# A change to a kernel

A Trainium2 kernel in Tile. Each change is traced through the code before it is run; then its result is given, and at the end why.

## The inputs

From the reference program:

~~~python
D_MODEL = 1024
BATCH = 1
SEQ = 128
DEPTH = 1
DEC_BATCH = 1
DEC_SEQ = 1024
PAST_LEN = 128
GRID_W = 64
MIX_WIDTH = D_MODEL
ATT_WIDTH = MIX_WIDTH // 2
SSM_WIDTH = MIX_WIDTH - ATT_WIDTH
HEAD_DIM = 64
N_ATT_HEADS = ATT_WIDTH // (2 * HEAD_DIM)
SSM_GROUP = 16
N_SSM_GROUPS = SSM_WIDTH // SSM_GROUP
SSM_STATE = 64
IN_WIDTH = 3 * ATT_WIDTH + SSM_WIDTH
D_FF = -(-8 * D_MODEL // (3 * 256)) * 256
N_MOD = 6
Q_BLOCK = 128
ROPE_BASE = 10000.0
NORM_EPS = 1e-6
kernel_name = "hybrid_diffattn_s5_prefix_dit_step"
~~~

The reference program's inputs, by name, type and shape:

~~~text
x_prompt: float32 [1, 128, 1024]
x_sample: float32 [1, 1024, 1024]
cache_k: float32 [1, 1, 128, 8, 64]
cache_v: float32 [1, 1, 128, 4, 128]
state_ssm_re: float32 [1, 1, 2, 32, 64]
state_ssm_im: float32 [1, 1, 2, 32, 64]
c: float32 [1, 1024]
c_ctx: float32 [1024]
w_mod: float32 [1, 1024, 6144]
b_mod: float32 [1, 6144]
norm_g: float32 [1, 4, 1024]
w_in: float32 [1, 1024, 2048]
lam_params: float32 [1, 4, 64]
subln_g: float32 [1, 128]
ssm_lambda_re: float32 [1, 2, 32, 64]
ssm_lambda_im: float32 [1, 2, 32, 64]
ssm_log_step: float32 [1, 2, 32]
ssm_b_re: float32 [1, 2, 32, 64, 16]
ssm_b_im: float32 [1, 2, 32, 64, 16]
ssm_c_re: float32 [1, 2, 32, 16, 64]
ssm_c_im: float32 [1, 2, 32, 16, 64]
ssm_d: float32 [1, 2, 512]
w_glu: float32 [1, 512, 512]
b_glu: float32 [1, 512]
w_o: float32 [1, 1024, 1024]
w_ffn_in: float32 [1, 1024, 5632]
w_ffn_out: float32 [1, 2816, 1024]
~~~

## The kernel

This version passes the check below. Parts that the changes do not touch are left out, as marked.

~~~python
import math
from contextlib import ExitStack
import numpy as np
import concourse.bass as bass
import concourse.tile as tile
from concourse import mybir
from concourse.masks import make_identity
from concourse._compat import with_exitstack
F32 = mybir.dt.float32
F32R = mybir.dt.float32r
BF16 = mybir.dt.bfloat16
I32 = mybir.dt.int32
# ... lines 13 to 16 left out
P = 128
D = 1024
# ... lines 19 to 23 left out
GC = 16
# ... lines 25 to 34 left out
NT = 9
NTOK = NT * P
NQ = NG // 4
NW = 256
EPS = 1e-6
LAM_INIT = 0.8 - 0.6
NKEY = NTOK
KC = 384
NB = 288
# ... lines 44 to 59 left out
):
    nc = tc.nc
    V, A, G, PE, DMA = nc.vector, nc.scalar, nc.gpsimd, nc.tensor, nc.sync
    def pool(name, bufs=1, space=None, side=None):
# ... lines 64 to 86 left out
    q_s = [dr.tile([P, ATT], F32, name=f"q_s{t}") for t in range(NT)]
    k_s = [dr.tile([P, ATT], F32, name=f"k_s{t}") for t in range(NT)]
    v_s = [dr.tile([P, ATT], F32, name=f"v_s{t}") for t in range(NT)]
# ... lines 90 to 94 left out
    o_s = [dr.tile([P, 4, P], F32, name=f"o_s{t}") for t in range(NT)]
    x1_s = [dr.tile([P, D], F32, name=f"x1_s{t}") for t in range(NT)]
# ... lines 97 to 114 left out
        V.tensor_single_scalar(yi, v.bitcast(I32), 1, op=ALU.logical_shift_right)
# ... lines 116 to 128 left out
    def rsqrt1s(pl, cols):
        ts = []
        for ss, scale, tag in cols:
            v, y, f = [pl.tile([P, 1], F32, tag=tag + n, name=tag + n) for n in "vyf"]
            yi = pl.tile([P, 1], I32, tag=tag + "i", name=tag + "i")
            ts.append([v, y, f, yi, yi.bitcast(F32)])
        for (v, y, f, yi, cur), (ss, scale, tag) in zip(ts, cols):
# ... lines 136 to 219 left out
    A.activation(silc[:, :, 0:2].rearrange("p k m -> p m k"), cc, AF.Silu)
# ... lines 221 to 235 left out
    def split_win(c0, kp):
        raw = win_raw.pop((c0, kp))
        pl = p1c if (CHUNKS + [GLU]).index(c0) % 2 else pw1
        wh = pl.tile([P, 2, NW], F32R, tag="wh", bufs=4, name="wh")
        wl = pl.tile([P, 2, NW], F32R, tag="wl", bufs=4, name="wl")
        A.copy(wh, raw)
        V.tensor_sub(wl, raw, wh)
        win_w[c0, kp] = (wh, wl)
# ... lines 244 to 252 left out
    GLU = 2048
# ... lines 254 to 261 left out
    def win_split(n):
        for _ in range(n):
            if wpos["split"] < len(WSEQ):
# ... lines 265 to 268 left out
                later.append(lambda: win_load(max(0, wpos["split"] + 2 - wpos["load"])))
# ... lines 270 to 300 left out
    ss = p0.tile([P, NT], F32, name="ss")
# ... lines 302 to 304 left out
        A.activation(jx, xt[t], AF.Square, accum_out=ss[:, t:t + 1])
# ... lines 306 to 328 left out
    def h_part(gi, k, eng):
# ... lines 330 to 333 left out
        pt = h0p.pop((gi, k))
# ... lines 335 to 338 left out
        elif eng == "V":
# ... lines 340 to 396 left out
    def win_mm(c0, t, tag=None):
        ps = (ps0.tile([P, 512], F32, tag=tag, bufs=1, name="ps_in") if tag else
              ps1.tile([P, 512], F32, tag="mm", bufs=3, name="ps_in"))[:, 0:NW]
        (a, off), (b, _) = hh[t], hl[t]
        for k in range(KD):
            w = win_w[c0, k // 2]
            wh, wl = w[0][:, k % 2, :], w[1][:, k % 2, :]
            la, lb = a[k][:, off:off + P], b[k][:, off:off + P]
            PE.matmul(ps, la, wh, start=(k == 0), stop=False)
            PE.matmul(ps, la, wl, start=False, stop=False)
            PE.matmul(ps, lb, wh, start=False, stop=(k == KD - 1))
            yield ps
    def win_evac(c0, t, ps):
        if c0 >= 1536:
# ... lines 411 to 415 left out
            else:
                st = p1c.tile([P, NW], F32, tag="st", bufs=3, name="st")
                A.copy(st, ps)
                later.append(lambda: DMA.dma_start(u_c[:, cu:cu + NW], st))
# ... lines 420 to 442 left out
        later.append(store)
# ... lines 444 to 453 left out
    def mod_out(j):
        rows = mod_rows(psm0.pop(j))
# ... lines 456 to 459 left out
        for i, n in enumerate(("sh1", "sc1")):
# ... lines 461 to 468 left out
    def step0(mms, ks):
        for k in ks:
            for n, g in enumerate(mms):
# ... lines 472 to 479 left out
    for d, cols in enumerate(((0, NCH), (NCH - 1, NS - 1))):
# ... lines 481 to 522 left out
    A.activation(cs, tr, AF.Sin, scale=0.5)
# ... lines 524 to 572 left out
    r2, rl = th[:, 1, :], tl[:, 1, :]
    V.tensor_scalar(ta, r2, 12288.0, -12288.0, ALU.add, ALU.add)
    V.tensor_sub(tb, r2, ta)
# ... lines 576 to 602 left out
    for b0 in range(0, NQD, 8):
# ... lines 604 to 608 left out
        if b0 == 0:
            for i, o in enumerate((pw[:, 0, 1, :], pw[:, 1, 1, :], fre, fim)):
# ... lines 611 to 651 left out
    for r, src in enumerate((c_re, c_im)):
        DMA.dma_start(craw[:, :, r, :], src[0].rearrange("d g c p -> (d g) c p"))
    for r, src in enumerate((b_re, b_im)):
# ... lines 655 to 680 left out
    def evac0(mms, t):
        win_evac(CHUNKS[0], t, out0.pop(mms))
# ... lines 683 to 782 left out
    def after(f):
        later.append(lambda: later.append(f))
    def build(pb2, Q, d, st):
        def prod(dst, i1, i2, m0, nm):
            s = slice(4 * d, 4 * d + 4)
            v = [prm[:, Q, i, s, None, :].to_broadcast([P, 4, nm, GC]) for i in (i1, i2)]
            a = [apw[:, r, Q, s, m0:m0 + nm][:, :, :, None].to_broadcast([P, 4, nm, GC]) for r in (0, 1)]
            tmp = pb2.tile([P, 4, 9, GC], F32, tag="btmp", bufs=2, name="btmp")
            G.tensor_tensor(tmp[:, :, 0:nm], v[0], a[0], ALU.mult)
            V.tensor_mul(dst, v[1], a[1])
            V.tensor_add(dst, dst, tmp[:, :, 0:nm])
        sm = pb2.tile([P, 4, 8, GC], F32, tag="sm", bufs=2, name="sm")
        prod(sm, 0, 1, d, 8)
        o = pb2.tile([P, 4, 9, GC], F32, tag="out", bufs=5, name="out")
        prod(o, 2, 3, 0, 9)
        after(lambda: DMA.dma_start(mat_s[Q][:, d, 0:576], o.rearrange("p g m c -> p (g m c)")))
        st[d] = (o, sm)
    def build_pe(pb2, Q, d, st):
# ... lines 801 to 825 left out
        later.append(rest)
# ... lines 827 to 834 left out
    def ssm_pipe(sp, Q):
# ... lines 836 to 844 left out
        A.activation(f2, f0, AF.Identity, bias=magic)
# ... lines 846 to 856 left out
        A.activation(f2, f0, AF.Identity, bias=magic)
# ... lines 858 to 865 left out
        r0 = 32 * o
        for g4 in range(4):
            PE.transpose(puc[:, g4 * NCC:(g4 + 1) * NCC],
                         uc[r0:r0 + NCC, gi + g4].rearrange("p i c -> p (i c)"), ident[r0:r0 + NCC, r0:r0 + NCC])
# ... lines 870 to 879 left out
        def tmp(n):
            return sp.tile([P, 2, 2, NS], F32, tag=n, bufs=2, name=n)
        def rotate(x, d, s):
            tA, tB = tmp("tA"), tmp("tB")
# ... lines 884 to 887 left out
        def rot_in(d):
# ... lines 889 to 898 left out
            St = tmp("St")
# ... lines 900 to 911 left out
        def rot_out(d, St):
# ... lines 913 to 935 left out
            Hp.append(H)
# ... lines 937 to 972 left out
        later.append(store)
# ... lines 974 to 979 left out
        if Q % 2 == 1:
            pts = []
            for hf_ in range(2):
# ... lines 983 to 986 left out
                pts.append(pt)
            for hf_ in range(2):
                A.copy(zl_[o][:, hf_ * 512:(hf_ + 1) * 512], pts[hf_])
    def ssm_last(sp):
# ... lines 991 to 1000 left out
        for r, dst in enumerate((new_re, new_im)):
# ... lines 1002 to 1011 left out
    class Pipe:
        def __init__(self, makers, every):
            self.makers, self.every, self.live, self.n = list(makers), every, [], 0
        def step(self):
            if self.makers and self.n in self.every:
                self.live.append(self.makers.pop(0)())
            self.n += 1
            for n, g in enumerate(list(self.live)):
# ... lines 1020 to 1027 left out
    def mod_steps(pl):
# ... lines 1029 to 1035 left out
        for n, (s, k) in enumerate(mseq):
# ... lines 1037 to 1043 left out
            if k == 1:
                if s in (0, 3):
                    br = pl.tile([P, 2, NW], F32, tag="br", bufs=1, name="br")
                    for i, src in enumerate((b_mod[0:1, MSEC[s]:MSEC[s] + D], norm_g[0, 1 + s // 3 * 2:2 + s // 3 * 2, :])):
                        DMA.dma_start(br[:, i, :], bass.AP(tensor=src.tensor, offset=src.offset,
                                                           ap=[[NW, 4], [0, 32], [1, NW]]))
            if k == KD - 1:
# ... lines 1051 to 1053 left out
                if s in (0, 3):
                    def gates(s=s, br=br, rows=rows):
# ... lines 1056 to 1060 left out
                        later.append(store)
                    later.append(gates)
# ... lines 1063 to 1075 left out
    def kv_steps(ktp):
# ... lines 1077 to 1088 left out
        def split(n):
            if n >= len(seq):
                return
            kin = kins.pop(seq[n])
# ... lines 1093 to 1099 left out
        for n, t in enumerate(seq):
            split(n + 1)
            ks = kss.pop(n)
# ... lines 1103 to 1130 left out
    def glu_mm(pl, c, late=0):
        zh, zl = zsp.pop(c)
        n = min(KC, L_LAT - c * KC)
        for m in range(4):
            ps = ps_t("pg") if m >= 4 - late else ps1.tile([P, 512], F32, tag="mm", bufs=3, name="pg")
            for k in range(4):
                wh, wl = win_w[GLU, m // 2 * 2 + k // 2]
                msl = slice(m % 2 * P, m % 2 * P + P)
                PE.matmul(ps[:, :KC], wh[:, k % 2, msl], zh[:, k, :], start=(k == 0), stop=False)
                PE.matmul(ps[:, :KC], wh[:, k % 2, msl], zl[:, k, :], start=False, stop=False)
# ... lines 1141 to 1146 left out
            later.append(lambda g=g, m=m: DMA.dma_start(z2_s[c][:, m, :], g))
            yield
            if m:
                later.pop(0)()
        later.pop(0)()
    def front_side():
# ... lines 1153 to 1167 left out
        while later:
            later.pop(0)()
# ... lines 1170 to 1203 left out
    STEPS = [(c0, t) for c0 in CHUNKS[1:] for t in range(NT)]
    EVERY = (0, 2, 5, 7, 10, 12, 15, 18)
    for s, (c0, t) in enumerate(STEPS):
        ci = 1 + s // NT
# ... lines 1208 to 1234 left out
    def rsqrt_pool(pl, ss, n, scale, tag, bufs=1, split=False):
# ... lines 1236 to 1271 left out
    def q_trans(t, h):
        pt = ps_t("pq").bitcast(F32R)
        for m in range(2):
            for i, s in enumerate((tl_[t]["qh"], tl_[t]["ql"])):
# ... lines 1276 to 1280 left out
    def dims(t):
        return (NT, 3, KC, kvd["l"]) if t < CH else (1, 1, P, kvd["c"])
    def qk(i, m):
# ... lines 1284 to 1299 left out
        u["S"].append(S)
        V.tensor_reduce(u["mx"][:, m:m + 1], S[:, 0:nc3, 0:cw], mybir.AxisListType.XY, ALU.max, negate=True)
    def ex_(i, m):
# ... lines 1303 to 1308 left out
        u["p"].append(p)
# ... lines 1310 to 1330 left out
    def pv(i):
        t, h = units[i]
        nk = dims(t)[0]
        u = us.pop(i)
# ... lines 1335 to 1354 left out
    def o_store(t):
        d = tl_.pop(t)
# ... lines 1357 to 1388 left out
    def wo_mm(t):
        ps = psw.tile([P, 2, 512], F32, tag="mm", bufs=3, name="pso")
        mh, ml = ts_[t]["mh"], ts_[t]["ml"]
        for k in range(KD):
            for i, (l, r) in enumerate(((mh, woh), (mh, wol), (ml, woh))):
# ... lines 1394 to 1407 left out
    vt = vp.tile([P, NT, ATT], F32, name="vt")
# ... lines 1409 to 1453 left out
    for i in range(NH - 2, N):
# ... lines 1455 to 1489 left out
        if j < N:
# ... lines 1491 to 1496 left out
            if tj + 1 < NT:
                q_trans(order[tj + 1], h)
            if h == NH - 1 and tj + 2 < NT:
# ... lines 1500 to 1502 left out
            if h == NH - 1 and tj + 2 < NT:
# ... lines 1504 to 1521 left out
        if i >= NH:
# ... lines 1523 to 1533 left out
            if h == 0 and ti + 2 < NT:
# ... lines 1535 to 1537 left out
    def post_a(n, mid=None, pl=None, x1=None):
        t = order[n]
        d = ts_[t]
        pl = pl or pmx
        st = pl.tile([P, 1], F32, tag="st", bufs=2, name="st")
        d["x1"] = pl.tile([P, D], F32, tag="x1", bufs=2, name="x1") if x1 is None else x1
        A.activation(d["x1"], d["ps"], AF.Square, accum_out=st)
        r = rsqrt1(pl, st, 1.0 / D, "ra")
        if mid:
            mid()
        V.scalar_tensor_tensor(d["x1"], d["ps"], r, gg1[0 if t < CH else 1], ALU.mult, ALU.mult)
        V.tensor_add(d["x1"], d["x1"], d["xr"])
# ... lines 1550 to 1558 left out
    def post_t(n):
        d = ts_[order[n]]
        d["pt"] = []
        for h in range(2):
# ... lines 1563 to 1566 left out
            d["pt"].append(pt)
    def post_c(n):
        if "pt" not in ts_[order[n]]:
            post_t(n)
        d = ts_.pop(order[n])
        mi = 0 if order[n] < CH else 1
        for h in range(2):
            pt = d["pt"][h]
            for j in range(4):
                k = 4 * h + j
                c = n * P
                while c < (n + 1) * P:
                    e = min((n + 1) * P, (c // NB + 1) * NB)
                    q = c // NB
                    dst = quart[q % 2]["A%d%d" % (1 + q // 2, 1 + h)]
                    A.activation(dst[:, j, c - q * NB:e - q * NB], pt[:, j * P + c - n * P:j * P + e - n * P],
                                 AF.Identity, bias=mods["sh2"][:, mi, k:k + 1], scale=mods["sc2"][:, mi, k:k + 1])
                    c = e
# ... lines 1585 to 1589 left out
    o_norm(tp)
    ts_[order[0]]["xr"] = xr0
    post_a(0, None, pa, pa.tile([P, NKEY], F32, tag="p0", bufs=2, name="x1")[:, 0:D])
    second = wo_mm(order[1])
    for _ in range(4):
        next(second)
    o_store(tp)
    post_b(0, pa, pa.tile([P, NKEY], F32, tag="p1", bufs=1, name="xn")[:, 0:D])
    for _ in second:
        pass
    post_t(0)
    mx_split(order[2])
    mx_load(order[3])
    pa_es.close()
    vp_es.close()
    kvd["es"].close()
    rp_es, rp = pool("rp", side="right")
    w0_es, w0 = pool("w0", side="right")
    pm_es, pmx = pool("pmx", side="right")
    slots = {"r": rp}
    def slot(tag, shape=(P, 4, NB), dt=F32R):
        return slots[tag[0]].tile(list(shape), dt, tag=tag, bufs=1, name=tag)
    quart = [{n: slot(f"r{4 * b + i}", dt=F32) for i, n in enumerate(("A11", "A12", "A21", "A22"))} for b in range(2)]
    aop = {}
    def a_split(n, b, src, th, tl, eng=None):
        h, l = slot(th), slot(tl)
        A.copy(h, src)
        (eng or V).tensor_tensor(l, src, h, ALU.subtract)
        aop[n, b] = (h, l)
    SUMS = {"S3": ("A11", "A21", "A11"), "S1": ("A21", "A22", "A21"), "S2": ("A22", "A11", "A22"),
            "S4": ("A12", "A22", "A12")}
    def a_sum(b, which, eng):
        x, y, out = [quart[b][n] for n in SUMS[which]]
        eng.tensor_tensor(out, x, y, ALU.add if which == "S1" else ALU.subtract)
    def s_split(which, b, th, tl, eng=None):
        a_split(which, b, quart[b][SUMS[which][2]], th, tl, eng)
    def xr_load(n):
        xr = pmx.tile([P, D], F32, tag="xr", bufs=1, name="xr")
        DMA.dma_start(xr, x_rows(order[n]))
        ts_[order[n]]["xr"] = xr
    post_c(0)
    gg1[0] = pmx.tile([P, D], F32, tag="gg", bufs=1, name="gg")
    DMA.dma_start(gg1[0], gate_s[0][0:1, :].to_broadcast([P, D]))
    raw, wop = {}, {}
    wlp = {}
    wring = [("w0", i) for i in range(6)]
    wpool = {"w0": w0}
    wslot = {}
    def w_load(f):
        if f >= NF:
            return
        for i, kh in ((0, 0), (1, 0), (1, 1), (0, 1)):
            raw[f, i, kh] = wpool["w0" if f % 2 == 0 else "wl"].tile([P, 4, P], F32, tag=f"raw{f % 2}{i}{kh}", bufs=1,
                                                                    name="raw")
            DMA.dma_start(raw[f, i, kh], wfi[:, 4 * kh:4 * kh + 4, i * DFF + f * P:i * DFF + (f + 1) * P])
    def w_split(f, n, src):
        pl, i = wring.pop(0)
        wslot[f, n] = [(pl, i), 2]
        h, l = [wpool[pl].tile([P, 4, P], F32R, tag=f"w{x}{i}", bufs=1, name=f"w{x}") for x in "hl"]
        A.copy(h, src)
        V.tensor_sub(l, src, h)
        wop[f, n] = (h, l)
    def w_step(f, s, e=None):
        if f >= NF:
            return
        e = e or (G if f < 2 else V)
        r11, r12, r21, r22 = raw[f, 0, 0], raw[f, 1, 0], raw[f, 0, 1], raw[f, 1, 1]
        if s == 0:
            w_split(f, 1, r11)
        elif s == 1:
            e.tensor_tensor(r11, r12, r11, ALU.subtract)
            t2 = wlp["t2"] = w0.tile([P, 4, P], F32, tag="t2", bufs=1, name="t2")
            e.tensor_tensor(t2, r22, r11, ALU.subtract)
            w_split(f, 6, t2)
        elif s == 2:
            w_split(f, 5, r11)
        elif s == 3:
            e.tensor_tensor(r12, r22, r12, ALU.subtract)
            w_split(f, 7, r12)
        elif s == 4:
# ... lines 1670 to 1675 stand in the diff
    wom = {}
    def wo_adv(n):
        m = wom.setdefault(n, [wo_mm(order[n]), 0])
        next(m[0])
        m[1] += 1
        if m[1] == KD:
            next(m[0], None)
    xr_load(1)
    mx_load(order[4])
    post_a(1)
    xr_load(2)
    w_load(0)
    wo_adv(2)
    mx_split(order[3])
    wo_adv(2)
    wo_adv(2)
    wo_adv(2)
    wo_adv(2)
    wo_adv(2)
    wo_adv(2)
    wo_adv(2)
    post_b(1)
    wo_adv(3)
    wo_adv(3)
    wo_adv(3)
    mx_load(order[5])
    post_a(2)
    mx_split(order[4])
    wo_adv(3)
    post_c(1)
    wo_adv(3)
    xr_load(3)
    post_b(2)
    wo_adv(3)
    xr_load(4)
    wo_adv(3)
    mx_load(order[6])
    wo_adv(3)
    wo_adv(4)
    post_a(3)
    wo_adv(4)
    mx_split(order[5])
# ... lines 1718 to 1724 stand in the diff
    wo_adv(4)
    wo_adv(4)
    wo_adv(4)
    wo_adv(4)
    post_a(4)
    mx_split(order[6])
    wo_adv(5)
    post_c(3)
# ... lines 1733 to 1740 stand in the diff
    wo_adv(5)
    wo_adv(5)
    wo_adv(5)
    mx_load(order[8])
    post_a(5)
    wo_adv(6)
    a_split("A11", 0, quart[0]["A11"], "r8", "r9", V)
    mx_split(order[7])
    wo_adv(6)
    xr_load(6)
# ... lines 1751 to 1760 stand in the diff
    wo_adv(6)
    post_a(6)
    wo_adv(7)
    wo_adv(7)
    post_c(5)
    mx_split(order[8])
    wo_adv(7)
    wo_adv(7)
    xr_load(7)
    wo_adv(7)
    wo_adv(7)
    wo_adv(7)
    post_b(6)
    xr_load(8)
    wo_adv(8)
    wo_adv(7)
    post_a(7)
    wo_adv(8)
    post_c(6)
# ... lines 1780 to 1792 stand in the diff
    pw_es.close()
    lp_es, lp = pool("lp", side="left")
    wl_es, wl = pool("wl", side="left")
    slots["l"] = lp
# ... lines 1797 to 1803 stand in the diff
    tmp_pool = {}
    later = []
    def tmp(n, b, f):
        x = n + "x" if f == b == 1 and n in ("s1", "sg") else n
        return (wl if x in ("s1", "sg") else tmp_pool[b]).tile([P, NB], F32, tag=f"{x}{b}", bufs=1, name=n)
    def g_store(f, b, h, g):
        later.append(lambda: DMA.dma_start(g_s[f][:, (2 * h + b) * NB:(2 * h + b + 1) * NB], g))
    un = {}
    def prod(f, i, b):
        u = un.setdefault((f, b), {})
        ps = u[i] = psf_.tile([P, 512], F32, tag="m", bufs=6, name=f"m{i}")[:, 0:NB]
        (ah, al), (wh, wl_) = aop[MUL[i][0], b], wop[f, i]
        for k in range(4):
            for j, (w, a) in enumerate(((wh, ah), (wh, al), (wl_, ah))):
                PE.matmul(ps, w[:, k, :], a[:, k, :], start=(k == 0 and j == 0), stop=(k == 3 and j == 2))
        w = wslot[f, i]
        w[1] -= 1
        if w[1] == 0:
            wring.append(w[0])
        def ready(n, *need, into=None):
            if n not in u and all(x in u for x in need):
                u[n] = u[into] if into else tmp(n, b, f)
                return True
        if ready("s1", 1):
            A.copy(u["s1"], u[1])
        if ready("u2", 6, "s1"):
            V.tensor_add(u["u2"], u[6], u["s1"])
        if ready("u4", 5, "u2"):
            V.tensor_add(u["u4"], u[5], u["u2"])
        if ready("u3", 7, "u2"):
            V.tensor_add(u["u3"], u[7], u["u2"])
        if ready("c", 5, "u3", "u4", into="u2"):
            V.tensor_add(u["c"], u[5], u["u3"])
        if ready("g2", 4, "u3", into="u3"):
            V.tensor_add(u["g2"], u[4], u["u3"])
            A.activation(u["g2"], u["g2"], AF.Silu)
        if ready("sg", 2, "s1"):
            V.tensor_add(u["sg"], u[2], u["s1"])
            A.activation(u["sg"], u["sg"], AF.Silu)
        if ready("g1", 3, "u4", into="u4"):
            V.tensor_add(u["g1"], u[3], u["u4"])
        if "g1" in u and "sg" in u and u.setdefault("d1", True):
            V.tensor_mul(u["g1"], u["g1"], u["sg"])
            g_store(f, b, 0, u["g1"])
            u["d1"] = False
        if "g2" in u and "c" in u and u.setdefault("d2", True):
            V.tensor_mul(u["g2"], u["g2"], u["c"])
            g_store(f, b, 1, u["g2"])
            u["d2"] = False
    def flush():
        now, later[:] = list(later), []
# ... lines 1855 to 1931 stand in the diff
        return tag, slot(tag, shape, dt)
    HEAD = 1
    chunks = [(0,), (1, 2), (3, 4), (5, 6), (7, 8)]
    NPAIR = sum(len(c) for c in chunks)
    TAIL = list(range(HEAD + 2 * NPAIR, NF))
    fo, W2, acc, wraw = {}, {}, {}, {}
    def take(shape, dt):
        big = int(np.prod(shape[1:])) > 1024
        tag = next((x for x in free if big != (x[0] == "p")), free[0])
        assert not (big and tag[0] == "p")
        free.remove(tag)
        return tag, slot(tag, shape, dt)
    def fo_load(f):
        fo[f] = dict(w=take((P, D), F32), g=take((P, NTOK), F32))
        DMA.dma_start(fo[f]["w"][1], wfo[:, f, :])
        DMA.dma_start(fo[f]["g"][1], g_s[f])
    def fo_split(f, n):
        tag, x = fo[f][n]
        h, l = [take((P, D if n == "w" else NTOK), F32R) for _ in range(2)]
        A.copy(h[1], x)
        V.tensor_sub(l[1], x, h[1])
        fo[f][n] = (h, l)
        free.append(tag)
    def fo_drop(f):
        d = fo.pop(f)
        for n in "gw":
            free.extend(x[0] for x in d[n])
    def fo_mm(ps, grp, i, halves):
        m = [(f, a, b) for f in grp for a, b in ((0, 0), (0, 1), (1, 0))]
        for n, (f, a, b) in enumerate(m):
            for hf_ in halves:
                PE.matmul(ps[:, hf_, :], fo[f]["g"][a][1][:, i * P:(i + 1) * P],
                          fo[f]["w"][b][1][:, hf_ * 512:(hf_ + 1) * 512], start=(n == 0), stop=(n == len(m) - 1))
    def w2_load(p):
        r = wraw[p] = [take((P, 2, 512), F32) for _ in range(3)]
        f = HEAD + 2 * p
        for k in range(2):
            DMA.dma_start(r[k][1].rearrange("p a n -> p (a n)"), wfo[:, f + k, :])
    def w2_tasks(p):
        at = {1: (0, 0), 7: (0, 1), 2: (1, 0), 3: (1, 1), 5: (2, 0), 6: (2, 1), 4: (1, 0)}
        W2[p] = {}
        def x(n):
            i, j = at[n]
            return wraw[p][i][1][:, j, :]
        def sub(o, a, b):
            G.tensor_tensor(x(o), x(a), x(b), ALU.subtract)
        def split(n):
            w = W2[p][n] = take((P, 2, 512), F32R)
            A.copy(w[1][:, 0, :], x(n))
            V.tensor_sub(w[1][:, 1, :], x(n), w[1][:, 0, :])
            if len(W2[p]) == 7:
                free.extend(t[0] for t in wraw.pop(p))
        return ([lambda: sub(5, 7, 1), lambda: sub(7, 3, 7), lambda: sub(6, 3, 5)] +
                [lambda n=n: split(n) for n in (1, 6, 2)] + [lambda: sub(4, 2, 6)] +
                [lambda n=n: split(n) for n in (3, 5, 4, 7)])
    def w2_drop(p, ns=range(1, 8)):
        free.extend(W2[p].pop(n)[0] for n in ns)
    units = [[(c, q, k) for q in range(4) for k in range(len(ch))] for c, ch in enumerate(chunks)]
    for c, u in enumerate(units):
        u.insert(len(u) if c == len(chunks) - 1 else len(u) // 2, (c, 8, 0))
    place = [i for u in units for i in range(len(u))]
    units = [x for u in units for x in u]
    g2 = {}
    def g2_load(s):
        if s >= len(units):
            return
        c, q, k = units[s]
        x = take((P, 2, 2, P) if q == 8 else (P, 7, P), F32)
        g2[s] = dict(x=x)
        for m, p in enumerate(chunks[c] if q == 8 else chunks[c][k:k + 1]):
            for j in range(2):
                src = g_s[HEAD + 2 * p + j].rearrange("p (t n) -> p t n", n=P)
                if q == 8:
                    DMA.dma_start(x[1][:, m, j, :], src[:, q, :])
                else:
                    DMA.dma_start(x[1][:, 1:3, :] if j else x[1][:, 0:4:3, :], src[:, q:q + 5:4, :])
    def g2_sums(s):
        if s >= len(units) or units[s][1] == 8 or "sum" in g2[s]:
            return
        g2[s]["sum"] = True
# ... lines 2012 to 2016 left out
    def g2_split(s):
# ... lines 2018 to 2025 left out
        free.append(tag)
        g2[s] = (h, l)
    GOP = {1: 0, 2: 1, 4: 2, 3: 3, 5: 4, 6: 5, 7: 6}
    def mm2(ps, s, p, n, ix, start, stop):
        h, l = [t[1][:, ix] if isinstance(ix, int) else t[1][:, ix[0], ix[1]] for t in g2[s]]
        w = W2[p][n][1]
        for j, (x, y) in enumerate(((h, w[:, 0, :]), (h, w[:, 1, :]), (l, w[:, 0, :]))):
            PE.matmul(ps, x, y, start=(start and j == 0), stop=(stop and j == 2))
    bg, urgent, pst2 = [], [], {}
    def unit(s):
        c, q, k = units[s]
        pairs = chunks[c]
        if q == 8:
            groups = [[[(p, n, (m, i)) for m, p in enumerate(pairs) for n, i in z]
                       for z in (((2, 1),), ((5, 0), (3, 1)))],
                      [[(p, 1, (m, 0)) for m, p in enumerate(pairs)]]]
# ... lines 2042 to 2047 left out
        for gi, g in enumerate(groups):
# ... lines 2049 to 2051 left out
            for j, z in enumerate(g):
                j = 1 - j if q < 8 and gi == 2 else j
                for x, (p, n, ix) in enumerate(z):
                    mm2(ps[:, j, :], s, p, n, ix, first and x == 0, last and x == len(z) - 1)
                    for _ in range(min(2, len(urgent))):
                        urgent.pop(0)()
                    for _ in range(0 if urgent else -(-len(bg) // left)):
                        bg.pop(0)()
# ... lines 2060 to 2067 left out
        free.extend(x[0] for x in g2.pop(s))
# ... lines 2069 to 2074 left out
    for f in range(2, NF):
        for n, i in enumerate(ORD):
            flush()
            if wsteps:
                w = wsteps.pop(0)
                w_step(*w)
                if w[1] == 6:
                    later.append(lambda f=w[0] + 2: w_load(f))
            if f == NF - 1:
                if n == 1:
                    fo_load(0)
                elif n == 2:
                    w2_load(0)
                elif n == 3:
                    bg.extend([lambda: fo_split(0, "w"), lambda: fo_split(0, "g")] + w2_tasks(0))
                elif n == 5:
                    g2_load(0)
            for b in range(2):
                if bg:
                    bg.pop(0)()
                prod(f, i, b)
            if f == NF - 1:
                free.extend(FREE[i])
    flush()
# ... lines 2099 to 2106 left out
    acc2 = [[px.tile([P, n, 512], F32, name=f"acc{q}{i}") for i, n in enumerate((2, 2, 2, 1))] for q in range(4)]
    acc8 = [px.tile([P, 2, 512], F32, name="acc8"), px.tile([P, 1, 512], F32, name="acc8x")]
    free.extend(f"p{i}" for i in range(3))
# ... lines 2110 to 2116 left out
    bg.extend([lambda: g2_sums(0), lambda: g2_split(0), lambda: g2_sums(1), lambda: w2_load(1)] + tk1[:H1] +
              [lambda: g2_split(1), lambda: g2_sums(2)] + tk1[H1:])
    for n, i in enumerate((4, 0, 5, 1, 6, 2, 7, 3, 8)):
        ps = pso.tile([P, 2, 512], F32, tag="o", bufs=4, name="fo")
# ... lines 2121 to 2126 left out
        for _ in range(HP):
            if bg:
                bg.pop(0)()
# ... lines 2130 to 2134 left out
    def x1_load(n):
        if n < NT:
# ... lines 2137 to 2144 left out
    for s, (c, q, k) in enumerate(units[:-1]):
        flush()
# ... lines 2147 to 2155 left out
        elif not last:
# ... lines 2157 to 2162 left out
            elif u == 7:
                mid = tk2[:3]
            elif u == 8:
# ... lines 2166 to 2178 left out
        if u == 0 and c > 1:
            urgent.extend(pre + post + tk2[MD:])
# ... lines 2181 to 2183 left out
        while urgent:
            urgent.pop(0)()
# ... lines 2186 to 2192 left out
    def gate_rows2():
        out = []
        for m in range(2):
            g = take((P, D), F32)[1]
            DMA.dma_start(g, gate_s[1][m:m + 1, :].to_broadcast([P, D]))
            out.append(g)
        return out
    gg2 = gate_rows2()
    xt.extend(take((P, D), F32)[1] for _ in range(2))
# ... lines 2202 to 2205 left out
    def fin_a(n):
        s = px.tile([P, 1], F32, tag="s1", bufs=4, name="s1")
        A.activation(xt[0], acc_of(n), AF.Square, accum_out=s)
# ... lines 2209 to 2216 left out
    def fin_b(ns):
        rs = rsqrt1s(px, [(x1r[n][1], 1.0 / D, f"rc{n % 2}") for n in ns])
        for n, r in zip(ns, rs):
            x, a = x1r.pop(n)[0], acc_of(n)
# ... lines 2221 to 2225 left out
            later.append(store)
    for n in range(NT - 1):
        flush()
# ... lines 2229 to 2231 left out
        ps = pso.tile([P, 2, 512], F32, tag="o", bufs=4, name="fo")
        fo_mm(ps, TAIL, seq[n], (0, 1))
        if n in PA:
# ... lines 2235 to 2237 left out
            free.append(t[0])
# ... lines 2239 to 2241 left out
        for _ in range(2):
            if rest:
                rest.pop(0)()
        if n in FB:
            fin_b(FB[n])
    flush()
    n = NT - 1
# ... lines 2249 to 2257 left out
    ps = []
    for hf_ in range(2):
        ps.append(pso.tile([P, 2, 512], F32, tag="o", bufs=4, name="fo"))
        fo_mm(ps[hf_], TAIL, seq[n], (hf_,))
    (xa, sa, fa), (xb, sb, fb) = x1r.pop(n - 2), x1r.pop(n - 1)
# ... lines 2263 to 2268 left out
    A.activation(fb, fb, AF.Copy, scale=rb)
# ... lines 2270 to 2298 left out
def kernel(**inputs):
# ... lines 2300 to 2306 left out
    named += list(zip(("rope_cos", "rope_sin"), _rope_tables()))
    for name, value in named:
        a = np.ascontiguousarray(value)
        arrays[f"in_{name}_dram"] = a
        args.append(nc.dram_tensor(f"in_{name}_dram", a.shape, _mybir.dt.from_np(a.dtype), kind="ExternalInput").ap())
    for i, (shape, dtype) in enumerate(_OUTS):
        dt = _mybir.dt.from_np(np.dtype(dtype))
        args.append(nc.dram_tensor(f"out_{i}_dram", shape, dt, kind="ExternalOutput").ap())
# ... lines 2315 to 2318 left out
~~~

## The check

Each version is built for the chip and then run in the instruction-level simulator with its race detector on. The run must end, and the outputs must be finite and agree with the reference within bounds. A version can fail by a data race, a semaphore race, a deadlock, NaN or inf, wrong values, a read of memory that it has not written, or a refusal by the build. The simulator fills memory that was never written with NaN and refuses most reads of bytes that still belong to an earlier tile. Tile gives a tile its slot at its first write; tiles of one tag take their slots in the order in which the code first writes them, while other ready work may be reordered; a deadlock over slots is found when the kernel is built.

## Change 1, to the kernel above

~~~diff
--- before.py
+++ after.py
@@ -1670,6 +1670,8 @@
             w_split(f, 2, r21)
         elif s == 5:
             w_split(f, 3, r22)
+        elif s == 7:
+            w_split(f, 8, r12)
         else:
             e.tensor_tensor(r21, r21, wlp["t2"], ALU.subtract)
             w_split(f, 4, r21)
@@ -1718,7 +1720,7 @@
     w_step(0, 0)
     post_c(2)
     post_b(3)
-    w_step(0, 1, V)
+    w_step(0, 4)
     xr_load(5)
     wo_adv(4)
     wo_adv(4)
@@ -1733,8 +1735,8 @@
     mx_load(order[7])
     post_b(4)
     wo_adv(5)
-    w_step(0, 2)
-    w_step(0, 3)
+    w_step(0, 7)
+    w_step(0, 5)
     wo_adv(5)
     wo_adv(5)
     wo_adv(5)
@@ -1751,10 +1753,9 @@
     post_c(4)
     post_b(5)
     wo_adv(6)
-    w_step(0, 4)
     wo_adv(6)
     wo_adv(6)
-    w_step(0, 6)
+    a_split("A11", 1, quart[1]["A11"], "r12", "r13", V)
     a_split("A12", 0, quart[0]["A12"], "r10", "r11", G)
     wo_adv(6)
     wo_adv(6)
@@ -1780,13 +1781,9 @@
     wo_adv(8)
     wo_adv(8)
     wo_adv(8)
-    a_sum(0, "S3", G)
     post_b(7)
+    a_sum(0, "S3", V)
     wo_adv(8)
-    a_split("A22", 0, quart[0]["A22"], "r12", "r13", V)
-    a_sum(0, "S1", G)
-    a_sum(0, "S2", G)
-    a_sum(0, "S4", G)
     wo_adv(8)
     wo_adv(8)
     pmh_es.close()
@@ -1797,7 +1794,9 @@
     wpool["wl"] = wl
     wring.append(("wl", 6))
     w_load(1)
-    post_a(NT - 1, lambda: s_split("S1", 0, "l0", "l1"))
+    a_split("A12", 1, quart[1]["A12"], "l10", "l11", V)
+    a_split("A21", 0, quart[0]["A21"], "l12", "l13", V)
+    post_a(NT - 1)
     psw_es.close()
     psf_es, psf_ = pool("psf", space=PSUM)
     MUL = {1: ("A11", 1), 2: ("A12", 2), 3: ("S4", 3), 4: ("A22", 4), 5: ("S1", 5), 6: ("S2", 6), 7: ("S3", 7)}
@@ -1855,77 +1854,99 @@
         for x in now:
             x()
     tmp_pool[0] = wl
-    a_split("A11", 1, quart[1]["A11"], "l8", "l9", G)
-    prod(0, 4, 0)
+    PL = {0: ("A11", "A12"), 1: ("A21", "A22")}
+    pl_ = {}
+    def plain_mm(b, h):
+        pl_[b, h] = []
+        for ns in ((1, 2), (8, 3)):
+            ps = psf_.tile([P, 512], F32, tag="m", bufs=6, name="mp")[:, 0:NB]
+            for x, (a, n) in enumerate(zip(PL[h], ns)):
+                (ah, al), (wh, wl_) = aop[a, b], wop[0, n]
+                for k in range(4):
+                    for j, (w, v) in enumerate(((wh, ah), (wh, al), (wl_, ah))):
+                        PE.matmul(ps, w[:, k, :], v[:, k, :], start=(x == 0 and k == 0 and j == 0),
+                                  stop=(x == 1 and k == 3 and j == 2))
+            pl_[b, h].append(ps)
+        if (b, h) == (1, 1):
+            wring.extend(wslot[0, n][0] for n in (1, 2, 3, 8))
+    def plain_ev(b, h):
+        g, u = pl_.pop((b, h))
+        o = tmp({(0, 0): "sg", (1, 0): "sg", (0, 1): "u3", (1, 1): "s1"}[b, h], b, 0)
+        A.activation(o, g, AF.Silu)
+        V.tensor_mul(o, u, o)
+        g_store(0, b, h, o)
+    plain_mm(0, 0)
+    a_split("A22", 0, quart[0]["A22"], "l8", "l9", V)
     post_c(NT - 2)
     w_load(2)
-    prod(0, 1, 0)
-    prod(0, 5, 0)
-    w_step(0, 5)
-    s_split("S2", 0, "l4", "l5", G)
-    a_split("A12", 1, quart[1]["A12"], "l10", "l11", V)
     post_b(NT - 1)
-    s_split("S3", 0, "l2", "l3", G)
-    prod(0, 1, 1)
-    s_split("S4", 0, "l6", "l7", V)
-    prod(0, 2, 1)
-    prod(0, 2, 0)
-    prod(0, 6, 0)
+    a_sum(0, "S1", V)
+    plain_mm(1, 0)
+    plain_ev(0, 0)
+    a_sum(0, "S2", V)
+    s_split("S1", 0, "l0", "l1", V)
     w_step(1, 0)
-    prod(0, 7, 0)
-    prod(0, 3, 0)
     w_step(1, 4)
+    s_split("S2", 0, "l4", "l5", V)
+    plain_mm(0, 1)
+    flush()
+    plain_ev(1, 0)
+    post_c(NT - 1)
+    a_split("A21", 1, quart[1]["A21"], "r3", "r2", V)
+    a_split("A22", 1, quart[1]["A22"], "l12", "l13", V)
     pm_es.close()
     w1_es, w1 = pool("w1", side="right")
     tmp_pool[1] = wpool["w1"] = w1
     wring.extend([("w1", i) for i in range(7, 10)])
+    prod(1, 1, 0)
+    s_split("S3", 0, "l2", "l3", V)
+    w_step(1, 1)
     flush()
-    prod(1, 1, 0)
-    post_c(NT - 1)
+    plain_ev(0, 1)
+    prod(1, 2, 0)
+    plain_mm(1, 1)
+    a_sum(0, "S4", V)
+    s_split("S4", 0, "l6", "l7", V)
+    prod(1, 1, 1)
+    w_step(1, 2)
     a_sum(1, "S3", V)
+    flush()
+    plain_ev(1, 1)
+    prod(1, 2, 1)
+    w_step(1, 3)
     a_sum(1, "S1", V)
-    prod(1, 1, 1)
-    a_split("A22", 1, quart[1]["A22"], "l12", "l13", V)
-    s_split("S1", 1, "l14", "r0", V)
-    prod(1, 2, 0)
-    prod(1, 2, 1)
     a_sum(1, "S2", V)
-    w_step(1, 1)
-    w_step(1, 2)
-    prod(0, 4, 1)
+    prod(1, 6, 0)
     s_split("S2", 1, "r3", "r1", V)
-    prod(0, 5, 1)
+    flush()
     prod(1, 5, 0)
-    s_split("S3", 1, "r2", "r6", V)
-    a_sum(1, "S4", G)
-    prod(0, 6, 1)
-    w_step(1, 3)
     w_step(1, 5)
-    s_split("S4", 1, "r4", "r7", V)
-    prod(0, 7, 1)
+    s_split("S3", 1, "r2", "r0", V)
     prod(1, 7, 0)
     w_step(1, 6)
-    prod(1, 6, 0)
-    prod(0, 3, 1)
+    a_sum(1, "S4", V)
+    s_split("S1", 1, "l14", "r4", V)
+    prod(1, 6, 1)
     w_load(3)
+    prod(1, 3, 0)
+    s_split("S4", 1, "r6", "r7", V)
+    prod(1, 4, 0)
+    flush()
+    w_step(2, 0)
+    prod(1, 7, 1)
     prod(1, 5, 1)
-    prod(1, 6, 1)
     flush()
-    prod(1, 3, 0)
-    w_step(2, 0)
-    prod(1, 4, 0)
     w_step(2, 1, V)
     prod(1, 3, 1)
     prod(1, 4, 1)
-    prod(1, 7, 1)
     flush()
     w_step(2, 2)
     ORD = (1, 6, 5, 7, 2, 3, 4)
     LEAD = 3
     wsteps = [(f, s) for f in range(2, NF) for s in range(7)][LEAD:]
-    FREE = {1: ("r8", "r9", "l8", "l9"), 6: ("l4", "l5", "r3", "r1"), 5: ("l0", "l1", "l14", "r0"),
-            7: ("l2", "l3", "r2", "r6"), 2: ("r10", "r11", "l10", "l11"), 3: ("l6", "l7", "r4", "r7"),
-            4: ("r12", "r13", "l12", "l13")}
+    FREE = {1: ("r8", "r9", "r12", "r13"), 6: ("l4", "l5", "r3", "r1"), 5: ("l0", "l1", "l14", "r4"),
+            7: ("l2", "l3", "r2", "r0"), 2: ("r10", "r11", "l10", "l11"), 3: ("l6", "l7", "r6", "r7"),
+            4: ("l8", "l9", "l12", "l13")}
     free = ["r5"]
     def take(shape, dt):
         tag = free.pop(0)
~~~

### Trace

1. The hunks in order.
- H1: `w_step` gains `s == 7`, which splits `r12` as weight 8.
- H2/H3/H4: the f=0 weight steps become 0, 4, 7, 5. A11 of b=1 is split into r12/r13.
- H5: `a_sum(0,"S3")` moves to V. The A22 split and the other sums of b=0 leave this place.
- H6: A12,1 goes to l10/l11 and A21,0 to l12/l13. `post_a(NT-1)` loses its callback.
- H7: `plain_mm` and `plain_ev` replace the seven products of f=0 (PSUM tag m, bufs=6). The f=1 work is reordered, several r/l tags are reassigned, and `FREE` changes.

2. H1 weights. `w_load` gives `raw[f, i, kh]`, so r11=(i0,kh0), r12=(i1,kh0), r21=(i0,kh1) and r22=(i1,kh1). Steps 0, 4, 7, 5 split 1=r11, 2=r21, 8=r12, 3=r22, and none modifies a raw tile. `plain_mm` pairs (1,2) with (A.1, A.2) for i=0, and (8,3) for i=1. The second index of A is the k-half `1 + h`, so kh0 meets A.1 and kh1 meets A.2. Both are full K=1024 sums of 24 matmuls. The loop's `wsteps` use s in 0..6, so the new branch never takes over the `else`.

3. PSUM group. The flags give start only at x=k=j=0 and stop only at x=1, k=3, j=2. The output is 288 fp32 = 1152 B in its own 2 KiB tile. The Trainium skill's PSUM page asks that the first matmul clear the bits and that two groups open at once in one bank × quadrant not both do so; both hold.

4. Is the right half silu'd and stored? `prod` builds `sg` from products 1+2 (gate, i=0), and `g1` is the up half times it. `plain_ev` takes `g, u` as (gate, up), writes Silu(g) to o, then `V.tensor_mul(o, u, o)`. That has one PSUM input and one SBUF input, within the VectorE rule of one PSUM tensor input. The columns `(2*h+b)*NB` match q=2h+b, as `post_c` fills quarters with `quart[q % 2]` and `1 + q // 2`.

5. Are the quarters complete when split? Boundaries are 288, 576, 864, 1152. q=0 ends in n=2, q=1 in n=4, q=2 in n=6, q=3 in n=8. A11,1 is split after `post_c(4)`. A12,1 comes later. A21,0 and A22,0 come after `post_c(6)`. A21,1 and A22,1 come after `post_c(NT - 1)`. All are complete.

6. In-place sums. S3: A11-=A21. S1: A21+=A22. S2: A22-=A11, which then holds A11-A21. S4: A12-=A22. For b=0 the order is S3, S1, S2, S4. A11 and A12 are split before S3, A21 before S1, and A22 before S2 and S1. For b=1, A11, A12, A21 and A22 are all split before `a_sum(1, "S3")`, then S3, S1, S2, S4 follow. Each `s_split` follows its sum and precedes any overwrite. The values are right.

7. Weight ring. It starts w0:0..5. f=0 pops 0 (n=1), 1 (n=2), 2 (n=8), 3 (n=3). wl6 is appended, giving 4, 5, 6. `w_step(1,0)` takes 4, `w_step(1,4)` takes 5, w1 7..9 are added, and `w_step(1,1)` takes 6. `plain_mm(1,1)` returns 0, 1, 3, 2, and `prod(1,1,1)` returns 4. Step (1,2) takes 7. `prod(1,2,1)` returns 5. Then (1,3) takes 8, (1,5) takes 9, (1,6) takes 0, and f=2 takes 1, 3, 2. The ring is never empty. The last reads of `wop[0,*]` are in `plain_mm(1,1)`, ahead of the rewrite. `wslot[0, n][0]` is the (pool, index) tuple that the ring expects.

8. Weight step order for f=1: 0, 4, 1, 2, 3, 5, 6. Weight 1 is split before r11 changes, weight 2 before step 6 changes r21, and t2 is made by step 1 from original r22. Each product follows its weight: 2 after step 4, 6 after 1, 5 after 2, 7 after 3, 3 after 5, 4 after 6. `w_load(3)` follows step 6, and `w_load(2)` follows all f=0 splits. All 14 products of f=1 are issued.

9. The `ready` chain. b=0 runs 1, 2, 6, 5, 7, 3, 4: u2 at 6, u4 at 5, u3 and c at 7. b=1 runs 1, 2, 6, 7, 5, 3, 4: u3 at 7, then u4 before c at 5. c overwrites u2 only after u3 and u4 exist. Good.

10. Temporaries. `plain_ev` uses sg0, sg1, u30 and s11. `plain_ev(1,0)` runs before `tmp_pool[1]` is set, but x="sg" selects `wl`, so that key is not read. The store of sg0 is flushed before `prod(1,2,0)` writes the tag again. u30 is flushed before `prod(1,7,0)`. s11 and sg1 are not reused until f=2, because f=1, b=1 takes the "x" names. `prod` used these tags already, so there is no space growth.

11. PSUM slots. Six plain tiles fill the tag. m1,b0 is the seventh, after `plain_ev(0,0)` freed two. `plain_mm(1,1)` needs two more, and `plain_ev(1,0)` and `plain_ev(0,1)` stand before it. The longest-held tile of the f=1 products, m5 of b=0, is released at `prod(1,7,0)`, the very next product tile. No tile waits on a later one.

12. l tags. l12/l13 hold A21,0, last read by `plain_mm(0,1)`, before `a_split("A22", 1, ..., "l12", "l13")`. The l8/l9 tile stays A22,0 until the loop ends. Every other l tag has one tile here.

13. r tags. r3 is `quart[0]["A22"]`. `a_split("A21", 1, ..., "r3", "r2")` stands before `a_sum(0, "S4", V)`, which still reads quart[0] A22. Is that a deadlock? The new r3 tile's first write must wait for that read. For a cycle, S4 would have to depend on the new tile. S4 needs only the S2 result and the earlier split of A12,0. It takes no slot and uses neither PSUM nor w1. It is ready work, so it may be placed ahead of the blocked `A.copy`; `plain_mm(1,1)` then follows. No cycle shows, though this is an inversion of code order against slot order and depends on the reordering allowed for ready work.

14. Remaining r tags. r2 (A21,0): its readers S3, S1, the A21 split and the S1 split all stand before. r3/r2 are retaken by S2,1 and S3,1 after `plain_mm(1,1)`. r1 follows the S4,0 split, and r0 the S3,0 split. r4 (A11,1) is taken after the S3,1 split, r6 after the S1,1 split, and r7 after `a_sum(1,"S4")`. In `s_split("S4", 1, "r6", "r7")` the source is r5, freed only after. `FREE` lists match `aop` for all seven, and with r5 they cover r0..r13 and l0..l14.

15. Pool moves. `post_c(NT - 1)` now precedes `pm_es.close()`, so any read of pmx by its transposes lies inside the pool's life. The lines of `post_b` are left out; `post_b(NT - 1)` still precedes both.

16. Weighing. Values, weight ring, PSUM, temporaries and free lists all close. The riskiest access is the S4 read of quart[0] A22 after tag r3 has been given to A21,1. It closes because `a_sum(0, "S4", V)` depends on nothing behind that split. If the scheduler could not move it forward, the result would be a build-time deadlock, and that is the main residual risk. The forecast is that the version passes.

Verdict before the run: it passes the check (chance of passing: 80 in 100).

### Result

The version deadlocked.

~~~text
DeadlockException: Deadlock detected!
Tile r3_9727 (needed by I-9729, InstTensorCopy from kernel.py::1616) is waiting for a slot of tag 'r3' (without tag= or offset=, a tile's tag is its name) of pool 'rp' (bufs=1); all of that tag's slots are held by r3_8594.
If the tiles on a line above must be live at the same time, raise bufs= for their tag or give some of them another tag.
  line 2336, in kernel: with _tile.TileContext(nc) as tc:
~~~

## Trying a fix

The message says that the `A.copy` at line 1616 cannot give r3_9727 a slot, because r3_8594 holds the only one. Tag r3 is first `quart[0]["A22"]`, from `f"r{4 * b + i}"` with b=0, i=3. The change adds `a_split("A21", 1, quart[1]["A21"], "r3", "r2", V)` while `a_sum(0, "S4", V)`, which subtracts `quart[0]["A22"]` from A12, stands further down. The older tile therefore has a reader in code after its successor's first write. Step 13 saw this inversion and relied on S4 being moved forward; the build shows that it was not. A repair must finish every reader of r3_8594 before the split. S4 needs only the S2 sum and the earlier A12 split, so it can follow `s_split("S2", 0, ...)`. Moving it keeps all tags and `FREE` unchanged.

~~~diff
--- before.py
+++ after.py
@@ -1889,4 +1889,5 @@
     w_step(1, 4)
     s_split("S2", 0, "l4", "l5", V)
+    a_sum(0, "S4", V)
     plain_mm(0, 1)
     flush()
@@ -1906,5 +1907,4 @@
     prod(1, 2, 0)
     plain_mm(1, 1)
-    a_sum(0, "S4", V)
     s_split("S4", 0, "l6", "l7", V)
     prod(1, 1, 1)
~~~

All five uses of the old r3 tile, the A22 split, S1, S2, the S2 split and S4, now precede its reuse. S4 still follows S2 and the A12 split, so values hold, and its result stays in r1 until the S4 split, ahead of r1's reuse. No tile or byte is added. The other retaken r and l tags have their readers first in code. A second fault in the reordered pools or left-out lines remains possible. Chance of passing: 83 in 100.

The patched version passed the check.

The run confirms that the build gets past slot `r3` and that the check finds nothing further; the patched version was not run on a chip. The patch cures the fault and gives up only S4's later place. "A repair must finish every reader" is false: `l14`, free until `s_split("S1", 1, "l14", "r4", V)`, could have taken the split, untried. "All five uses" leaves out the writes by `post_c`.

## Why change 1 failed

The rule comes from the message and from `bufs=1` in `slot`: the next tile of a one-slot tag waits for the old tile's last accessor. S4 is written on V behind the split's own subtract, which needs the blocked copy, so a cycle closes if V keeps that order; that edge is likely. Before the change, `a_sum(0, "S4", G)` stood well before `s_split("S2", 1, "r3", "r1", V)`.

On a chip. The build stops while the instructions are being ordered, so no program exists and nothing reaches a chip.

The trace in hindsight. Step 13 went wrong. It found the exact pair and then closed it with "No cycle shows", assuming that S4, having its data ready, would be placed ahead of the blocked `A.copy`. That ready work may be reordered does not bring S4 forward if V keeps its written order: behind the split's subtract, which needs the blocked copy, S4 is then not ready.

The printed code showed `bufs=1` in `slot`, a reader of the old tile after the new tile's first write, and S4 on the same engine as the split's subtract. Step 16 repeated the assumption and ranked the deadlock as residual.

Step 14's remaining retakes of r0, r1, r2, r4, r6 and r7 do have their last readers written first. The recounts of the weight ring, the PSUM tiles and the product order also stand; the patched version passed with all of them.

To carry over. When a change retakes a one-slot tag, find the last reader of the old tile in written order. If it stands after the new tile's first write, and needs that write through its data, through another slot or, where its engine keeps the written order, through work written earlier on that engine, treat it as a deadlock and do not count on reordering to lift it.
